# A change to a kernel

A Trainium2 kernel in raw Bass. Each change is traced through the code before it is run; then its result is given, and at the end why.

## The inputs

From the reference program:

~~~python
D_MODEL = 2048
BATCH = 1
SEQ = 256
DEPTH = 2
CHUNK = 64
Q_BLOCK = 128
ROPE_THETA = 10000.0
NORM_EPS = 1e-6
HEAD_NORM_EPS = 1e-5
NEG_INF = -1e30
N_EVEN = (DEPTH + 1) // 2
N_ODD = DEPTH // 2
A_WIDTH = D_MODEL // 2
A_HD = 64
A_HEADS = A_WIDTH // A_HD
A_KV = max(1, A_HEADS // 8)
A_GROUP = A_HEADS // A_KV
SWA_WINDOW = 128
SWA_CHUNKS = SWA_WINDOW // CHUNK
B_WIDTH = D_MODEL - A_WIDTH
B_HD = 128
B_HEADS = B_WIDTH // (2 * B_HD)
C_HEADS = 4
C_DK = D_MODEL // 2 // C_HEADS
C_DV = D_MODEL // C_HEADS
C_RANK = 16
GATE_TAU = 16.0
AB_SIZES = (A_HEADS * A_HD, A_KV * A_HD, A_KV * A_HD, A_WIDTH,
            B_HEADS * 2 * B_HD, B_HEADS * 2 * B_HD, B_WIDTH, B_WIDTH)
AB_IN = sum(AB_SIZES)
AB_MIX = A_WIDTH + B_WIDTH
C_SIZES = (C_HEADS * C_DK, C_HEADS * C_DK, C_HEADS * C_DV, C_HEADS * C_DV, C_RANK)
C_IN = sum(C_SIZES)
C_MIX = C_HEADS * C_DV
kernel_name = "chunk_causal_hybrid_swa_diff_gla"
_drawn_inputs = setup_inputs
def setup_inputs(seed: int = 0) -> dict:
    key = jax.random.key(seed)
    ks = jax.random.split(key, 17)
    f32 = jnp.float32
    nrm = lambda k, shape, s: jax.random.normal(k, shape, f32) * s
    return {
        "x": nrm(ks[0], (BATCH, SEQ, D_MODEL), 1.0),
        "norm_g": 1.0 + nrm(ks[1], (DEPTH, D_MODEL), 0.02),
        "final_g": 1.0 + nrm(ks[2], (D_MODEL,), 0.02),
        "ab_w_in": nrm(ks[3], (N_EVEN, D_MODEL, AB_IN), D_MODEL ** -0.5),
        "ab_w_out": nrm(ks[4], (N_EVEN, AB_MIX, D_MODEL), AB_MIX ** -0.5),
        "a_sinks": nrm(ks[5], (N_EVEN, A_HEADS), 0.5),
        "b_lq1": nrm(ks[6], (N_EVEN, B_HD), 0.1),
        "b_lk1": nrm(ks[7], (N_EVEN, B_HD), 0.1),
        "b_lq2": nrm(ks[8], (N_EVEN, B_HD), 0.1),
        "b_lk2": nrm(ks[9], (N_EVEN, B_HD), 0.1),
        "b_head_g": 1.0 + nrm(ks[10], (N_EVEN, 2 * B_HD), 0.02),
        "c_w_in": nrm(ks[11], (N_ODD, D_MODEL, C_IN), D_MODEL ** -0.5),
        "c_w_gate2": nrm(ks[12], (N_ODD, C_RANK, C_HEADS * C_DK), C_RANK ** -0.5),
        "c_gate_b": nrm(ks[13], (N_ODD, C_HEADS * C_DK), 0.1),
        "c_head_g": 1.0 + nrm(ks[14], (N_ODD, C_DV), 0.02),
        "c_w_out": nrm(ks[15], (N_ODD, C_MIX, D_MODEL), C_MIX ** -0.5),
    }
def setup_inputs(seed=0):
    import zlib
    import numpy as np
    out = dict(_drawn_inputs(seed))
    spreads = {}
    factors = {'final_g': 2.769, 'a_sinks': 8.0, 'b_lk2': 3.085, 'b_head_g': 6.511, 'c_head_g': 6.122}
    for name, (base, spread) in spreads.items():
        noise = np.random.default_rng([zlib.crc32(name.encode()), seed]).standard_normal(out[name].shape)
        drawn = base * np.exp(spread * noise) if base else spread * noise
        out[name] = __import__('jax').numpy.asarray(drawn.astype(out[name].dtype))
    for name, factor in factors.items():
        out[name] = (out[name] * factor).astype(out[name].dtype)
    return out
~~~

## The kernel

This version passes the check below. Parts that the changes do not touch are left out, as marked.

~~~python
import math
from contextlib import ExitStack
import numpy as np
import concourse.bass as bass
from concourse import mybir
F32 = mybir.dt.float32
F32R = mybir.dt.float32r
U32 = mybir.dt.uint32
ALU = mybir.AluOpType
ACT = mybir.ActivationFunctionType
AX_X = mybir.AxisListType.X
P = 128
D = 2048
S = 256
NT = S // P
KT = D // P
CHUNK = 64
A_HD, A_HEADS, A_KV = 64, 16, 2
A_GROUP = A_HEADS // A_KV
B_HD, B_HEADS = 128, 4
B_MAPS = 2 * B_HEADS
C_HEADS, C_DK, C_DV, C_RANK = 4, 256, 512, 16
C_DKS = C_HEADS * C_DK
# ... lines 24 to 28 left out
N = 512
HALVES = 8
UNITS = 4
SPLIT_RING = 4
AQ, AK = 0, A_HEADS * A_HD
AG = AK + 2 * A_KV * A_HD
BQ = AG + D // 2
# ... lines 36 to 46 stand in the diff
POS = {(k, c): p for p, (k, c, _, _, _) in enumerate(BLOCKS, 1)}
_widths = [("ident", P), ("cosA", NT * 32), ("sinA", NT * 32), ("cosB", NT * 64), ("sinB", NT * 64),
# ... lines 49 to 64 left out
    row = np.arange(P)[:, None]
# ... lines 66 to 71 left out
    same = row // CHUNK == col // CHUNK
# ... lines 73 to 77 left out
TASKS = []
def _plan():
    add = TASKS.append
    def tiles(tag, kts=range(KT)):
        for kt in kts:
# ... lines 83 to 94 left out
    for g in range(4):
        add((f"bkT{g}", "act"))
# ... lines 97 to 107 stand in the diff
    for t in range(NT):
        for c in range(2):
            add((f"z{t}{c}", "dve"))
    for name in ("cum0", "rev0", "far0", "cum1", "tail1"):
# ... lines 112 to 124 stand in the diff
        for t in range(NT):
            add((f"OC{h}{t}", "dve" if t else "act"))
    tiles("u")
_plan()
TASK = {name: k for k, (name, _) in enumerate(TASKS)}
# ... lines 130 to 135 stand in the diff
def freed(k):
    return TASKS[k][1], sum(e == TASKS[k][1] for _, e in TASKS[:k + 1])
class Steps:
    def __init__(self, eng, sem):
        self.eng, self.sem, self.n = eng, sem, 0
    def did(self, ins):
        ins.then_inc(self.sem, 1)
        self.n += 1
        return self.n
    def wait(self, n=None):
        self.eng.wait_ge(self.sem, self.n if n is None else n)
def build(nc, x, consts, gains, bhg, chg, final_g, w_ab_in, w_ab_out, w_c_in, w_c_out, sinks, lams,
          gate2, gate_b, out):
    W = {"ab_in": w_ab_in, "ab_out": w_ab_out, "c_in": w_c_in, "c_out": w_c_out}
    with ExitStack() as ctx:
        def sb(name, shape, dt=F32):
            return ctx.enter_context(nc.sbuf_tensor(name, shape, dt))
        def sem(name):
            return ctx.enter_context(nc.semaphore(name))
        xres = sb("xres", [P, NT, D])
# ... lines 156 to 167 left out
        tB = sb("tB", [P, N])
# ... lines 169 to 172 left out
        def area(at, *shape):
            a = arena[:, at:at + int(np.prod(shape))]
            if len(shape) == 1:
                return a
            names = "abcd"[:len(shape)]
            return a.rearrange(f"p ({' '.join(names)}) -> p {' '.join(names)}", **dict(zip(names[1:], shape[1:])))
        aq = area(0, NT, 1024)
        bqT = area(0, B_MAPS, S)
        bq = area(2048, NT, 1024)
        bk = area(4096, NT, 1024)
        pB = area(2048, B_MAPS, 384)
        bv = area(6144, NT, 1024)
# ... lines 185 to 197 stand in the diff
        v = area(0, NT, D)
        zs = area(4096, NT, C_DKS)
        gs = area(6144, NT, C_DKS)
# ... lines 201 to 204 left out
        qeT = area(4096, 8, S)
        keT = area(6144, 8, S)
        a0T = area(8192, 8, P)
        kkT = area(9216, 8, P)
        w1T = area(10240, 8, P)
        qe = area(11264, NT, C_DKS)
        ke = area(13312, NT, C_DKS)
        a0 = area(15360, C_DKS)
        k0 = area(16384, C_DKS)
        w1 = area(17408, C_DKS)
        att = area(11264, C_HEADS, 384)
# ... lines 216 to 221 stand in the diff
        mask = c_("mask")
        mask_a1 = mask.rearrange("p (g c) -> p g c", c=CHUNK)[:, 0:5:2, :]
        mask_t0 = mask[:, 3 * CHUNK:5 * CHUNK]
        mask_b1 = mask[:, CHUNK:5 * CHUNK]
        tri = c_("tri").bitcast(U32)
        at = [0]
# ... lines 228 to 237 left out
        mx_a, neg_a, sum_a, ex_a, r_a, es_a = (sm(NT, A_HEADS) for _ in range(6))
# ... lines 239 to 241 left out
        acc = [[ctx.enter_context(nc.psum_tensor(f"acc{p}{t}", [P, N], F32)) for t in range(NT)] for p in range(2)]
# ... lines 243 to 245 left out
        x_in = [sem(f"x_in{i}") for i in range(4)]
# ... lines 247 to 250 left out
        acc_free = sem("acc_free")
        task_ready = sem("task_ready")
        task_free = {"act": sem("task_free_act"), "dve": sem("task_free_dve")}
# ... lines 254 to 257 left out
        sig_done = sem("sig_done")
        gain_ready = sem("gain_ready")
        lam_summed, lam_exped = sem("lam_summed"), sem("lam_exped")
        max_ready = sem("max_ready")
        exp_a_done, exp_b_done = sem("exp_a_done"), sem("exp_b_done")
        w_ready = sem("w_ready")
# ... lines 264 to 270 stand in the diff
        factor_ready = sem("factor_ready")
        fin = [sem(f"fin{i}") for i in range(3)]
        stored = sem("stored")
        act_step, dve_step = sem("act_step"), sem("dve_step")
        block = ctx.enter_context(nc.Block())
        def width_of(p):
            return BLOCKS[p - 1][4]
        def wait_free(eng, name):
            who, n = freed(TASK[name])
            eng.wait_ge(task_free[who], n)
# ... lines 281 to 297 stand in the diff
                    load(matrix, b * N + col0, N, b + p0)
            ov = out.rearrange("o (t p) n -> (o p) t n", p=P)
            for i, (ts, cols) in enumerate(RESULT):
                sp.wait_ge(fin[i], NT if i == 2 else 1)
                sp.dma_start(ov[:, ts, cols], xres[:, ts, cols]).then_inc(stored, 16)
            sp.wait_ge(stored, 16 * len(RESULT))
        @block.gpsimd
        def _(pool):
# ... lines 306 to 310 left out
            for i in range(4):
                pool.dma_start(lam_in[:, i, :], lams[i].broadcast_to([P, B_HD])).then_inc(small_in, 16)
            for pad in (lrh, lrl):
                nc.gpsimd.memset(pad[:, KT * C_RANK:].bitcast(F32), 0.0).then_inc(lr_pad, 1)
            pool.wait_ge(task_ready, TASK[f"y{KT - 1}"] + 1)
            pool.dma_start(g2[0:C_RANK, :], gate2).then_inc(gate_in, 16)
# ... lines 317 to 323 stand in the diff
        @block.scalar
# ... lines 325 to 331 stand in the diff
                    if j % 2 == 0:
                        act.wait_ge(raw_in[j // 2], 16 * p)
                    if n >= SPLIT_RING:
# ... lines 335 to 341 stand in the diff
            def task(name):
                act.wait_ge(task_ready, TASK[name] + 1)
                return bank(name)
            def stationary(tag, g, kts):
                for kt in kts:
                    A(xTh[:, kt, :], task(f"{tag}{kt}")[:, 0:S], ACT.Copy, scale=gain[:, g, kt:kt + 1]).then_inc(xh_done, 1)
# ... lines 348 to 366 left out
            def copy_out(name, dst):
                A(dst, task(name)[:, :].rearrange("p (a b) -> p a b", b=dst.shape[2]), ACT.Copy).then_inc(task_free["act"], 1)
            exps = []
            for m in range(B_MAPS):
                for t in range(NT):
# ... lines 372 to 376 left out
                          accum_out=sum_b[:, t, m:m + 1]).then_inc(exp_b_done, 1)
                    exps.append(exp_b)
# ... lines 379 to 386 stand in the diff
            def head_norms(k, src, junk, width):
                out = []
                for h in range(4):
                    for t in range(NT):
                        def one(h=h, t=t):
                            if t == 0:
                                wait_free(act, f"O{k}{h}" if k == "B" else f"OC{h}1")
                            square("head", junk, src[:, t, h * width:(h + 1) * width], head[k][0][:, h, t:t + 1])
                        out.append(one)
# ... lines 396 to 412 stand in the diff
                elif kind == "r":
                    sigmoid(p, 1)
                elif kind in ("out0", "out1"):
                    n = sum(b[0] in ("out0", "out1") for b in BLOCKS[:p])
                    for t in range(NT):
                        act.wait_ge(*((acc_free, p + 1) if t else (tile_added, n)))
                        square("row", junkO, xres[:, t, c * N:(c + 1) * N], ssq[1 if kind == "out0" else 2][:, t, c:c + 1])
            def take_scores():
                copy_out("akT", akT)
                for name, dst in (("aqT", aqT), ("bqT", bqT), ("bkT", bkT)):
# ... lines 423 to 439 stand in the diff
                    b = task(f"{name}{c}")
                    for i, (d, scale) in enumerate(dst):
                        ins = A(d[0:rows, c * N:(c + 1) * N], b[0:rows, :], ACT.Exp, scale=scale)
                    ins.then_inc(task_free["act"], 1)
                for name, dst, rows in (("cum0", ((qe[:, 0, :], s), (ke[:, 0, :], -s)), P), ("rev0", ((a0, s),), P),
                                        ("far0", ((k0, s),), CHUNK), ("cum1", ((qe[:, 1, :], s), (ke[:, 1, :], -s)), P),
                                        ("tail1", ((w1, s),), P)):
                    for c in range(2):
# ... lines 448 to 469 stand in the diff
                act.wait_ge(x_in[i], 16)
            for t in range(NT):
# ... lines 472 to 481 stand in the diff
                    take_scores()
                if (kind, c) == ("bg", 0):
# ... lines 484 to 487 left out
                    sqrt(root, mean)
                if (kind, c) == ("v", 1):
# ... lines 490 to 502 stand in the diff
            after_block(NB)
            sqrt(root, mean)
            act.wait_ge(factor_ready, roots[0])
            ts, cols = RESULT[1]
            A(xres[:, 1, cols], xres[:, 1, cols], ACT.Copy, scale=rstd[2][:, 1:2]).then_inc(fin[1], 1)
        @block.vector
        def _(dve):
            V = nc.vector
            steps = Steps(dve, dve_step)
            def halves(p, js, extra=None):
                w = width_of(p)
                for j in js:
                    dve.wait_ge(hi_done, (p - 1) * HALVES + j + 1)
                    V.tensor_tensor(wl[:, j % SPLIT_RING, :, 0:w], raw[:, j // 2, 2 * (j % 2):2 * (j % 2) + 2, 0:w],
                                    wh[:, j % SPLIT_RING, :, 0:w].bitcast(F32), ALU.subtract).then_inc(lo_done, 1)
                    if extra:
                        extra.pop(0)()
                    if (p, j) in TILES_AFTER:
                        stationary(*TILES_AFTER[p, j])
            def task(name):
                dve.wait_ge(task_ready, TASK[name] + 1)
                return bank(name)
            def emptied(ins):
                ins.then_inc(task_free["dve"], 1)
            highs = [0]
            def stationary(tag, g, kts):
                for kt in kts:
                    b = task(f"{tag}{kt}")
                    highs[0] += 1
                    dve.wait_ge(xh_done, highs[0])
                    emptied(V.scalar_tensor_tensor(out=xTl[:, kt, :], in0=b[:, 0:S], scalar=gain[:, g, kt:kt + 1],
                                                   in1=xTh[:, kt, :].bitcast(F32), op0=ALU.mult, op1=ALU.subtract))
            def then(ins):
                steps.did(ins)
                steps.wait()
# ... lines 538 to 579 left out
            def after_block(p):
                kind, c, _, _, _ = BLOCKS[p - 1]
# ... lines 582 to 588 stand in the diff
                    for t in range(NT):
                        for dst, src in zip(table("A", t) + table("B", t), ("cosA", "sinA", "cosB", "sinB")):
# ... lines 591 to 605 stand in the diff
                    for t in range(NT):
                        cos, sin = table(name, t)
                        shape = dict(a=2, c=cos.shape[1])
                        ins = rotate(o[t][:, :].rearrange("p (n a c) -> p n a c", **shape),
# ... lines 610 to 635 left out
                elif kind in ("out0", "out1"):
                    for t in range(NT):
                        ins = V.tensor_tensor(xres[:, t, cols], o[t][:, :], xres[:, t, cols], ALU.add)
                        if t == 0:
                            ins.then_inc(tile_added, 1)
                elif kind == "v":
# ... lines 642 to 649 stand in the diff
                    late = slice(CHUNK, P)
                    ins = V.scalar_tensor_tensor(out=w1[late, cols], in0=o[1][late, :], scalar=rq[late, 1:2],
# ... lines 652 to 657 stand in the diff
                    steps.did(V.scalar_tensor_tensor(out=a0[:, cols], in0=o[0][:, :], scalar=rstd[1][:, 0:1],
# ... lines 659 to 663 left out
                ins.then_inc(acc_free, 1)
            def masked(name, out_, src, mask_, total):
                return V.tensor_tensor_reduce(out=out_, in0=src, in1=mask_, scale=1.0, scalar=-3.0e38, op0=ALU.add,
                                              op1=ALU.max, accum_out=total)
            def take_scores():
# ... lines 669 to 676 stand in the diff
                    steps.did(masked("B", pB[:, m, 0:P], b[:, 0:P], mask_t0, mx_b[:, 0, m:m + 1]))
                    emptied(masked("B", pB[:, m, P:384], b[:, P:384], mask_b1, mx_b[:, 1, m:m + 1]))
                steps.wait()
# ... lines 680 to 687 left out
            for h in range(B_HEADS):
                for t in range(NT):
                    def differ(h=h, t=t):
# ... lines 691 to 698 left out
                        V.scalar_tensor_tensor(out=pB[:, 2 * h, cols], in0=pB[:, 2 * h, cols], scalar=r_b[:, t, 2 * h:2 * h + 1],
# ... lines 700 to 734 stand in the diff
                    for c in range(2):
# ... lines 736 to 739 left out
                    V.scalar_tensor_tensor(out=gs[:, t, :], in0=zs[:, t, :], scalar=-1.0, in1=zs[:, t, :],
                                           op0=ALU.mult, op1=ALU.min).then_inc(nz_ready, 1)
            def log_sigmoid():
                for t in range(NT):
                    dve.wait_ge(ln_done, t + 1)
# ... lines 745 to 754 stand in the diff
                    for t in range(NT):
# ... lines 756 to 759 left out
            def final_gain(c):
                dve.wait_ge(fg_in, 16)
                dve.wait_ge(sq_done, NT * (1 + 4 + c + 1))
                cols = slice(c * N, (c + 1) * N)
# ... lines 764 to 772 stand in the diff
                dve.wait_ge(small_in, 8 * 16)
# ... lines 774 to 776 left out
                V.tensor_copy(gain[:, 3, :].rearrange("p (h k) -> p h k", k=4),
                              hg[:, 2:6].unsqueeze(1).broadcast_to([P, C_HEADS, 4])).then_inc(gain_ready, 1)
# ... lines 779 to 783 left out
                ins.then_inc(lam_summed, 1)
                dve.wait_ge(lam_exped, 1)
                then(V.tensor_tensor(lam, lam_exp[:, 0:1], lam_exp[:, 1:2], ALU.subtract))
                then(V.tensor_scalar(lam, lam, LAMBDA_INIT, None, ALU.add))
# ... lines 788 to 796 stand in the diff
                if (kind, c) == ("bg", 0):
# ... lines 798 to 810 left out
                if (kind, c) == ("r", 0):
# ... lines 812 to 818 stand in the diff
                    log_sigmoid()
# ... lines 820 to 830 left out
        def _(pe):
            MM = nc.tensor.matmul
            def half(p, j, par, w, tag):
# ... lines 834 to 843 left out
                ins.then_inc(half_used, 1)
            def one_block(p, par, tag, w=N, between=None):
                if not isinstance(p, int) or p > 1:
                    pe.wait_ge(acc_free, p - 1)
                for j in range(HALVES):
# ... lines 849 to 856 stand in the diff
            def blocks(kind, cs, tag, between=None):
                for c in cs:
                    p = POS[kind, c]
                    one_block(p, p % 2, tag, between=(between or {}).get(c))
            def begin(name):
                k = TASK[name]
                if k >= BANKS:
                    wait_free(pe, TASKS[k - BANKS][0])
                return bank(name)
            def done(ins):
                ins.then_inc(task_ready, 1)
            def turn(name, sources, rows=P):
                b = begin(name)
                for i, s in enumerate(sources):
                    ins = nc.tensor.transpose(b[:, i * rows:(i + 1) * rows], s, ident[0:rows, 0:rows])
                done(ins)
            def turns(tag, kts):
                for kt in kts:
                    c = kt // 4
                    if tag == "y" and kt < 8:
                        src, k = ya, kt
                        pe.wait_ge(pv_free, NT * A_KV)
                    elif tag == "y":
                        src, k = yb, kt - 8
                        pe.wait_ge(acc_free, POS["bg", c - 2] + 1)
                    elif tag == "h":
                        src, k = xres, kt
                        pe.wait_ge(acc_free, POS["out0", c] + 1)
                    elif tag == "u":
                        src, k = on, kt
                        pe.wait_ge(acc_free, POS["r", c] + 1)
                    else:
                        src, k = xres, kt
                        pe.wait_ge(x_in[c], 16)
                    turn(f"{tag}{kt}", [src[:, t, k * P:(k + 1) * P] for t in range(NT)])
            def change(tag, which):
                def job(i):
                    return lambda: turns(tag, (2 * i, 2 * i + 1))
# ... lines 895 to 904 stand in the diff
            def scores_a(h):
                b = begin(f"SA{h}")
                wait_free(pe, f"aqT{h // 4}")
                rows = slice(A_HD * (h % 2), A_HD * (h % 2) + A_HD)
# ... lines 909 to 931 left out
            pe.wait_ge(acc_free, POS["bv", 1] + 1)
            for h in range(B_HEADS):
                b = begin(f"OB{h}")
                wait_free(pe, f"PB{h}")
                slot, cols = pT[:, h % 4, :], slice(h * S, (h + 1) * S)
# ... lines 937 to 962 stand in the diff
            pe.wait_ge(lr_pad, 2)
# ... lines 964 to 977 left out
            pe.wait_ge(gate_ready, NT)
            for name, t, mat, rows in (("cum0", 0, "cum64", P), ("rev0", 0, "rev64", P), ("far0", 0, "rev128", CHUNK),
# ... lines 980 to 997 stand in the diff
                for t in range(NT):
                    first = t * P
# ... lines 1000 to 1043 left out
~~~

## The check

Each version is built for the chip and then run in the instruction-level simulator with its race detector on. The run must end, and the outputs must be finite and agree with the reference within bounds. A version can fail by a data race, a semaphore race, a deadlock, NaN or inf, wrong values, a read of memory that it has not written, or a refusal by the build. The simulator fills memory that was never written with NaN and refuses most reads of bytes that still belong to an earlier tile.

## Change 1, to the kernel above

~~~diff
--- before.py
+++ after.py
@@ -36,11 +36,11 @@
 BK, BV, BG = BQ + 1024, BQ + 2048, BQ + 3072
 CQ, CK, CV, CR = 0, C_DKS, 2 * C_DKS, 2 * C_DKS + C_HEADS * C_DV
 CLR = CR + C_HEADS * C_DV
-BLOCKS = [("kv", 0, "ab_in", AK, 2 * A_KV * A_HD)]
-BLOCKS += [(k, c, "ab_in", at + N * c, N) for k, at in (("aq", AQ), ("bq", BQ), ("bk", BK), ("ag", AG), ("bv", BV), ("bg", BG)) for c in range(2)]
+BLOCKS = [("aq", 0, "ab_in", AQ, N), ("kv", 0, "ab_in", AK, 2 * A_KV * A_HD), ("aq", 1, "ab_in", AQ + N, N)]
+BLOCKS += [(k, c, "ab_in", at + N * c, N) for k, at in (("bq", BQ), ("bk", BK), ("ag", AG), ("bv", BV), ("bg", BG)) for c in range(2)]
 BLOCKS += [("out0", c, "ab_out", N * c, N) for c in range(4)]
 BLOCKS += [("v", c, "c_in", CV + N * c, N) for c in range(4)]
-BLOCKS += [(k, c, "c_in", at + N * c, N) for k, at in (("q", CQ), ("k", CK)) for c in range(2)]
+BLOCKS += [(k, c, "c_in", at + N * c, N) for k, at in (("k", CK), ("q", CQ)) for c in range(2)]
 BLOCKS += [("r", c, "c_in", CR + N * c, N) for c in range(4)]
 BLOCKS += [("out1", c, "c_out", N * c, N) for c in range(4)]
 NB = len(BLOCKS)
@@ -97,11 +97,13 @@
     for m in range(B_MAPS):
         add((f"SB{m}", "dve"))
     for h in range(B_HEADS):
-        add((f"PB{h}", "dve"))
+        add((f"PB{h}", "act" if h % 2 else "dve"))
     for h in range(B_HEADS):
-        add((f"OB{h}", "act"))
-    for h in range(A_HEADS):
-        add((f"PA{h}", "act" if h % 2 else "dve"))
+        add((f"OB{h}", "dve" if h % 2 else "act"))
+    for i in range(A_HEADS // 2):
+        if i % 4 == 0:
+            add((f"PC{i // 4}", "act" if i else "dve"))
+        add((f"PA{i}", "dve" if i % 2 else "act"))
     tiles("y")
     tiles("h")
     add(("lr", "dve"))
@@ -112,13 +114,14 @@
         for c in range(2):
             add((f"{name}{c}", "act"))
     for g in range(4):
-        add((f"qeT{g}", "act"))
-    for g in range(4):
-        add((f"keT{g}", "dve" if g % 2 else "act"))
+        add((f"keT{g}", "act"))
     for g in range(2):
         add((f"a0T{g}", "act"))
-        add((f"w1T{g}", "dve"))
     add(("k0T", "act"))
+    for g in range(4):
+        add((f"qeT{g}", "dve"))
+    for g in range(2):
+        add((f"w1T{g}", "act"))
     for h in range(C_HEADS):
         add((f"SC{h}", "dve"))
     for h in range(C_HEADS):
@@ -130,6 +133,7 @@
 BANKS = 4
 TURN = [(0, i + 1) for i in range(6)] + [(1, 2), (1, 3)]
 TAKE = [(b + (j + 4) // HALVES, (j + 4) % HALVES) for b, j in TURN]
+EARLY = 3
 CHANGES = [("y", 1, POS["bg", 1]), ("h", 2, POS["out0", 3]), ("u", 3, POS["r", 3])]
 TILES_AFTER = {(last + b, j): (tag, g, (2 * i, 2 * i + 1)) for tag, g, last in CHANGES for i, (b, j) in enumerate(TAKE)}
 RESULT = [(slice(0, 1), slice(0, 3 * N)), (slice(1, 2), slice(0, 3 * N)), (slice(0, NT), slice(3 * N, D))]
@@ -185,13 +189,14 @@
         ya = area(8192, NT, 1024)
         aqT = area(10240, 8, S)
         bkT = area(10240, B_MAPS, S)
-        pT = area(10240, 4, 384)
+        pT = area(10240, 4, 512)
+        pC = [area(at, 4, P) for at in (5120, 5632)]
         pA = area(12288, A_HEADS, 320)
         yb = area(0, NT, 1024)
-        junkB = area(18304, S)
+        junkB = area(18560, S)
         akT = area(17408, A_KV, S)
-        av = area(17920, 3, P)
-        akr = area(18304, NT, A_KV, 2, A_HD)
+        av = area(17920, 5, P)
+        akr = area(16896, NT, A_KV, 2, A_HD)
         lam_in = area(6144, 4, B_HD)
         junk0 = area(12288, D)
         junkO = area(18304, N)
@@ -216,6 +221,9 @@
         on = area(12800, NT, D)
         junkC = area(16896, N)
         fg = area(4096, D)
+        def map_a(h, t):
+            cut = P if h % 2 == 0 else 320 - P
+            return pA[:, h, 0:cut] if t == h % 2 else pA[:, h, cut:320]
         def c_(name):
             return cst[:, CONST_AT[name][0]:CONST_AT[name][1]]
         ident = c_("ident")
@@ -264,7 +272,7 @@
         pt_used = sem("pt_used")
         pv_free = sem("pv_free")
         lr_pad, lr_hi, lr_split = sem("lr_pad"), sem("lr_hi"), sem("lr_split")
-        nz_ready, ln_done, gate_ready = sem("nz_ready"), sem("ln_done"), sem("gate_ready")
+        nz_ready, ez_done, ln_done, gate_ready = sem("nz_ready"), sem("ez_done"), sem("ln_done"), sem("gate_ready")
         ident_in, gain_in = sem("ident_in"), sem("gain_in")
         att_zero = sem("att_zero")
         tile_added = sem("tile_added")
@@ -281,17 +289,19 @@
         @block.sync
         def _(sp):
             xv = x.rearrange("o (t p) n -> (o p) t n", p=P)
-            for i in range(4):
-                sp.dma_start(xres[:, :, i * N:(i + 1) * N], xv[:, :, i * N:(i + 1) * N]).then_inc(x_in[i], 16)
             def load(matrix, first, width, p):
                 rows = W[matrix].rearrange("o (u k p) n -> (o p) u k n", p=P, k=4)
                 for u in range(UNITS):
-                    if not isinstance(p, int):
+                    if isinstance(p, int) and p == 1:
+                        sp.dma_start(xres[:, :, u * N:(u + 1) * N], xv[:, :, u * N:(u + 1) * N]).then_inc(x_in[u], 16)
+                    else:
                         sp.wait_ge(lo_done, (p - 2) * HALVES + (2 * u + 2))
                     cols = slice(first, first + width) if isinstance(first, int) else bass.ds(first, width)
                     sp.dma_start(raw[:, u, :, 0:width], rows[:, u, :, cols]).then_inc(raw_in[u], 16)
-            load("ab_in", AK, 2 * A_KV * A_HD, 1)
-            for kind, blocks in (("aq", 2), ("bq", 4), ("ag", 2), ("bv", 4), ("out0", 4), ("v", 4), ("q", 4), ("r", 4), ("out1", 4)):
+            load("ab_in", AQ, N, 1)
+            load("ab_in", AK, 2 * A_KV * A_HD, 2)
+            load("ab_in", AQ + N, N, 3)
+            for kind, blocks in (("bq", 4), ("ag", 2), ("bv", 4), ("out0", 4), ("v", 4), ("k", 2), ("q", 2), ("r", 4), ("out1", 4)):
                 p0 = POS[kind, 0]
                 _, _, matrix, col0, _ = BLOCKS[p0 - 1]
                 with sp.Fori(0, blocks) as b:
@@ -317,7 +327,7 @@
             pool.dma_start(gb, gate_b.broadcast_to([P, C_DKS])).then_inc(gate_in, 16)
             pool.dma_start(lrw.rearrange("p (k r) -> p k r", r=C_RANK),
                            w_c_in.rearrange("o (k p) n -> (o p) k n", p=P)[:, :, CLR:CLR + C_RANK]).then_inc(gate_in, 16)
-            pool.wait_ge(task_ready, TASK["keT0"] + 1)
+            pool.wait_ge(task_ready, TASK["w1T1"] + 1)
             nc.gpsimd.memset(att, 0.0).then_inc(att_zero, 1)
             pool.wait_ge(task_ready, TASK[f"SC{C_HEADS - 1}"] + 1)
             pool.dma_start(fg, final_g.broadcast_to([P, D])).then_inc(fg_in, 16)
@@ -325,7 +335,7 @@
         def _(act):
             A = nc.scalar.activation
             steps = Steps(act, act_step)
-            def halves(p, js, extra=None):
+            def halves(p, js, extra=None, each=4):
                 w = width_of(p)
                 for j in js:
                     n = (p - 1) * HALVES + j
@@ -335,7 +345,7 @@
                         act.wait_ge(half_used, n - SPLIT_RING + 1)
                     A(wh[:, j % SPLIT_RING, :, 0:w], raw[:, j // 2, 2 * (j % 2):2 * (j % 2) + 2, 0:w],
                       ACT.Copy).then_inc(hi_done, 1)
-                    for _ in range(min(4, len(extra or ()))):
+                    for _ in range(min(each, len(extra or ()))):
                         extra.pop(0)()
                     if (p, j) in TILES_AFTER:
                         stationary(*TILES_AFTER[p, j])
@@ -379,8 +389,7 @@
             for h in range(A_HEADS):
                 for t in range(NT):
                     def exp_a(h=h, t=t):
-                        cols = slice(0, P) if t == 0 else slice(P, 320)
-                        A(pA[:, h, cols], pA[:, h, cols], ACT.Exp, bias=neg_a[:, t, h:h + 1], scale=A_HD ** -0.5,
+                        A(map_a(h, t), map_a(h, t), ACT.Exp, bias=neg_a[:, t, h:h + 1], scale=A_HD ** -0.5,
                           accum_out=sum_a[:, t, h:h + 1]).then_inc(exp_a_done, 1)
                     exps.append(exp_a)
             exps.append(lambda: A(ex_a, es_a, ACT.Exp).then_inc(exp_a_done, 1))
@@ -396,17 +405,11 @@
                 return out
             norms_b = head_norms("B", yb, junkB, 2 * B_HD)
             norms_c = head_norms("C", on, junkC, C_DV)
-            def pt_out(name, n):
-                b = task(name)
-                if n >= 2 * B_HEADS:
-                    act.wait_ge(pt_used, n - 2 * B_HEADS + 1)
-                elif n >= B_HEADS:
-                    act.wait_ge(task_ready, TASK[f"OB{n - B_HEADS}"] + 1)
-                A(pT[:, n % 4, 0:S], b[:, 0:S], ACT.Copy)
-                A(pT[0:CHUNK, n % 4, S:384], b[0:CHUNK, S:384], ACT.Copy).then_inc(task_free["act"], 1)
+            def map_out(name, dst, w=N):
+                A(dst, task(name)[:, 0:w], ACT.Copy).then_inc(task_free["act"], 1)
             def after_block(p):
                 kind, c, _, _, _ = BLOCKS[p - 1]
-                if kind == "kv":
+                if p == 1:
                     sqrt(root, mean)
                 elif kind in ("ag", "bg"):
                     sigmoid(p, 0)
@@ -423,17 +426,21 @@
                     for g in range(4):
                         copy_out(f"{name}{g}", dst[:, 2 * g:2 * g + 2, :])
             def take_values():
-                for h in range(B_HEADS):
+                for h in (1, 3):
+                    map_out(f"PB{h}", pT[:, h, 0:384], 384)
+                for h in (0, 2):
                     copy_out(f"OB{h}", yb[:, :, h * S:(h + 1) * S])
-                for h in range(1, A_HEADS, 2):
-                    pt_out(f"PA{h}", B_HEADS + h)
-            def log_gates():
-                for t in range(NT):
-                    act.wait_ge(nz_ready, t + 1)
-                    steps.did(A(gs[:, t, :], gs[:, t, :], ACT.Exp))
-                for t in range(NT):
-                    steps.wait(steps.n - NT + 1 + t)
-                    A(gs[:, t, :], gs[:, t, :], ACT.Ln, bias=1.0).then_inc(ln_done, 1)
+                for i in range(0, A_HEADS // 2, 2):
+                    if i == 4:
+                        copy_out("PC1", pC[1])
+                    map_out(f"PA{i}", pT[:, i % 4, :])
+            def exp_gate(t):
+                act.wait_ge(nz_ready, t + 1)
+                A(gs[:, t, :], gs[:, t, :], ACT.Exp).then_inc(ez_done, 1)
+            def log_gate(t):
+                act.wait_ge(ez_done, t + 1)
+                A(gs[:, t, :], gs[:, t, :], ACT.Ln, bias=1.0).then_inc(ln_done, 1)
+            log_gates = [lambda f=f, t=t: f(t) for f in (exp_gate, log_gate) for t in range(NT)]
             def decays():
                 s = 1.0 / GATE_TAU
                 def exp(name, c, *dst, rows=P):
@@ -448,22 +455,20 @@
                         exp(name, c, *dst, rows=rows)
             def take_gla():
                 for g in range(4):
-                    copy_out(f"qeT{g}", qeT[:, 2 * g:2 * g + 2, :])
-                for g in (0, 2):
                     copy_out(f"keT{g}", keT[:, 2 * g:2 * g + 2, :])
                 for g in range(2):
                     b = task(f"a0T{g}")[:, :].rearrange("p (k c) -> p k c", c=P)
                     A(a0T[:, 4 * g:4 * g + 4, 0:CHUNK], b[:, :, 0:CHUNK], ACT.Copy)
                     A(kkT[:, 4 * g:4 * g + 4, CHUNK:P], b[:, :, CHUNK:P], ACT.Copy).then_inc(task_free["act"], 1)
-                A(kkT[:, :, 0:CHUNK], task("k0T")[:, :].rearrange("p (k c) -> p k c", c=CHUNK), ACT.Copy).then_inc(task_free["act"], 1)
+                copy_out("k0T", kkT[:, :, 0:CHUNK])
+                for g in range(2):
+                    copy_out(f"w1T{g}", w1T[:, 4 * g:4 * g + 4, :])
                 for h in range(C_HEADS):
                     A(on[:, 0, h * C_DV:(h + 1) * C_DV], task(f"OC{h}0")[:, :], ACT.Copy).then_inc(task_free["act"], 1)
             act.dma_start(cst[:, 0:P], consts[:, 0:P]).then_inc(ident_in, 16)
             act.dma_start(gain[:, 0, :], gains[0]).then_inc(gain_in, 16)
             act.wait_ge(gain_in, 16)
-            stationary("x", 0, range(4))
-            halves(1, (0, 1))
-            for j in range(2, HALVES):
+            for j in range(HALVES):
                 stationary("x", 0, (2 * j, 2 * j + 1))
                 halves(1, (j,))
             for i in range(4):
@@ -472,10 +477,10 @@
                 square("row", junk0, xres[:, t, :], ssq[0][:, t, 0:1])
             for p in range(2, NB + 1):
                 kind, c, _, _, _ = BLOCKS[p - 1]
-                extra = {"bv": exps, "bg": norms_b, "r": norms_c}.get(kind)
-                halves(p, range(4), extra if (kind, c) not in (("bv", 0), ("bg", 0), ("r", 0)) else None)
+                extra = {"bv": exps, "bg": norms_b, "r": norms_c}.get(kind, log_gates if (kind, c) == ("v", 3) else None)
+                halves(p, range(EARLY), extra if (kind, c) not in (("bv", 0), ("bg", 0), ("r", 0), ("v", 3)) else None)
                 after_block(p - 1)
-                if (kind, c) == ("aq", 0):
+                if (kind, c) == ("aq", 1):
                     act.wait_ge(lam_summed, 1)
                     A(lam_exp, lam_sum, ACT.Exp).then_inc(lam_exped, 1)
                 if (kind, c) == ("bv", 0):
@@ -490,13 +495,11 @@
                     act.wait_ge(gate_in, 48)
                     act.wait_ge(lr_pad, 1)
                     A(lrh[:, 0:KT * C_RANK], lrw, ACT.Copy).then_inc(lr_hi, 1)
-                if (kind, c) == ("v", 3):
-                    log_gates()
-                if (kind, c) == ("q", 0):
+                if (kind, c) == ("k", 0):
                     decays()
                 if (kind, c) == ("r", 0):
                     take_gla()
-                halves(p, range(4, 8), extra)
+                halves(p, range(EARLY, HALVES), extra, each=1 if kind == "v" else 4)
                 if (kind, c) in (("bg", 0), ("r", 0)):
                     k = "B" if kind == "bg" else "C"
                     sqrt(head[k][2], head[k][1])
@@ -582,7 +585,7 @@
                 cols = slice(c * N, (c + 1) * N)
                 dve.wait_ge(half_used, HALVES * p)
                 o = acc[p % 2]
-                if kind == "kv":
+                if p == 1:
                     dve.wait_ge(sq_done, NT)
                     row_norm(0)
                     dve.wait_ge(consts_in, 16)
@@ -591,15 +594,21 @@
                             half = dst.shape[1]
                             steps.did(V.tensor_scalar(dst, c_(src)[:, t * half:(t + 1) * half], rstd[0][:, t:t + 1], None, ALU.mult))
                     steps.wait()
+                if kind == "kv":
                     for t in range(NT):
                         cos, sin = table("A", t)
                         then(rotate(o[t][:, 0:P].rearrange("p (n a c) -> p n a c", n=A_KV, a=2),
                                     akr[:, t, :, 0, :].rearrange("p n (a c) -> p n a c", a=2), cos, sin))
                         steps.did(V.tensor_copy(akr[:, t, :, 1, :], akr[:, t, :, 0, :]))
-                    for rows, src, kt in ((slice(0, P), (0, slice(0, P)), 0), (slice(0, CHUNK), (0, slice(CHUNK, P)), 1),
-                                          (slice(CHUNK, P), (1, slice(0, CHUNK)), 1), (slice(0, CHUNK), (1, slice(CHUNK, P)), 2)):
+                    early, late = slice(0, CHUNK), slice(CHUNK, P)
+                    every = slice(0, P)
+                    places = [(every, (0, every), 0), (early, (0, late), 1), (late, (1, early), 1), (every, (1, every), 2),
+                              (early, (1, late), 3), (late, (0, late), 4)]
+                    steps.did(V.memset(av[late, 3, :], 0.0))
+                    steps.did(V.memset(av[early, 4, :], 0.0))
+                    for i, (rows, src, kt) in enumerate(places):
                         ins = V.tensor_scalar(av[rows, kt, :], o[src[0]][src[1], P:2 * P], rstd[0][src[1], src[0]:src[0] + 1], None, ALU.mult)
-                        if kt != 2:
+                        if i < len(places) - 1:
                             steps.did(ins)
                 elif kind in ("aq", "bq", "bk"):
                     name, dst = ("A", aq) if kind == "aq" else ("B", bq if kind == "bq" else bk)
@@ -642,8 +651,6 @@
                     for t in range(NT):
                         ins = V.tensor_scalar(v[:, t, cols], o[t][:, :], rstd[1][:, t:t + 1], None, ALU.mult)
                 elif kind == "q":
-                    if c == 0:
-                        wait_free(dve, "tail11")
                     for t in range(NT):
                         steps.did(V.scalar_tensor_tensor(out=qe[:, t, cols], in0=o[t][:, :], scalar=rq[:, t:t + 1],
                                                          in1=qe[:, t, cols], op0=ALU.mult, op1=ALU.mult))
@@ -652,6 +659,8 @@
                                                  in1=w1[late, cols], op0=ALU.mult, op1=ALU.mult)
                 elif kind == "k":
                     early = slice(0, CHUNK)
+                    if c == 0:
+                        wait_free(dve, "tail11")
                     for t in range(NT):
                         steps.did(V.scalar_tensor_tensor(out=ke[:, t, cols], in0=o[t][:, :], scalar=rstd[1][:, t:t + 1],
                                                          in1=ke[:, t, cols], op0=ALU.mult, op1=ALU.mult))
@@ -669,8 +678,8 @@
                 g3 = dict(c=CHUNK)
                 for h in range(A_HEADS):
                     b = task(f"SA{h}")
-                    steps.did(masked("A", pA[:, h, 0:P], b[:, 0:P], mask_t0, mx_a[:, 0, h:h + 1]))
-                    emptied(masked("A", pA[:, h, P:320].rearrange("p (g c) -> p g c", **g3),
+                    steps.did(masked("A", map_a(h, 0), b[:, 0:P], mask_t0, mx_a[:, 0, h:h + 1]))
+                    emptied(masked("A", map_a(h, 1).rearrange("p (g c) -> p g c", **g3),
                                    b[:, P:320].rearrange("p (g c) -> p g c", **g3), mask_a1, mx_a[:, 1, h:h + 1]))
                 for m in range(B_MAPS):
                     b = task(f"SB{m}")
@@ -700,35 +709,32 @@
                                                in1=tC[:, 0:w], op0=ALU.mult, op1=ALU.subtract).then_inc(w_ready, 1)
                         dve.wait_ge(w_ready, NT * h + t + 1)
                     jobs.append(differ)
-            def pt_out(name, n):
-                b = task(name)
-                if n >= 2 * B_HEADS:
-                    dve.wait_ge(pt_used, n - 2 * B_HEADS + 1)
-                elif n >= B_HEADS:
-                    dve.wait_ge(task_ready, TASK[f"OB{n - B_HEADS}"] + 1)
-                if n >= B_HEADS:
-                    V.tensor_copy(pT[:, n % 4, 0:S], b[:, 0:S])
-                    emptied(V.tensor_copy(pT[0:CHUNK, n % 4, S:384], b[0:CHUNK, S:384]))
-                else:
-                    emptied(V.tensor_copy(pT[:, n % 4, :], b[:, 0:384]))
+            def map_out(name, dst, w=N):
+                emptied(V.tensor_copy(dst, task(name)[:, 0:w]))
+            def outputs_a(g):
+                dve.wait_ge(pt_used, A_GROUP // 2 * (g + 1))
+                for t in range(NT):
+                    then(V.tensor_tensor(tB[:, :].rearrange("p (h d) -> p h d", d=A_HD),
+                                         acc[g][t][:, :].rearrange("p (h d) -> p h d", d=A_HD),
+                                         r_a[:, t, g * A_GROUP:(g + 1) * A_GROUP].unsqueeze(2).broadcast_to([P, A_GROUP, A_HD]),
+                                         ALU.mult))
+                    y = ya[:, t, g * N:(g + 1) * N]
+                    V.tensor_tensor(y, y, tB[:, :], ALU.mult).then_inc(pv_free, 1)
+                    dve.wait_ge(pv_free, NT * g + t + 1)
             def take_values():
-                for h in range(B_HEADS):
-                    pt_out(f"PB{h}", h)
-                for h in range(0, A_HEADS, 2):
-                    pt_out(f"PA{h}", B_HEADS + h)
+                for h in (0, 2):
+                    map_out(f"PB{h}", pT[:, h, 0:384], 384)
                 dve.wait_ge(exp_a_done, NT * A_HEADS + 1)
                 then(V.tensor_tensor(r_a, sum_a, ex_a, ALU.add))
                 then(V.reciprocal(r_a, r_a))
-                for g in range(A_KV):
-                    dve.wait_ge(pt_used, A_GROUP * (g + 1))
-                    for t in range(NT):
-                        then(V.tensor_tensor(tB[:, :].rearrange("p (h d) -> p h d", d=A_HD),
-                                             acc[g][t][:, :].rearrange("p (h d) -> p h d", d=A_HD),
-                                             r_a[:, t, g * A_GROUP:(g + 1) * A_GROUP].unsqueeze(2).broadcast_to([P, A_GROUP, A_HD]),
-                                             ALU.mult))
-                        y = ya[:, t, g * N:(g + 1) * N]
-                        V.tensor_tensor(y, y, tB[:, :], ALU.mult).then_inc(pv_free, 1)
-                        dve.wait_ge(pv_free, NT * g + t + 1)
+                for h in (1, 3):
+                    emptied(V.tensor_copy(yb[:, :, h * S:(h + 1) * S], task(f"OB{h}")[:, :].rearrange("p (t c) -> p t c", c=S)))
+                map_out("PC0", pC[0].rearrange("p a b -> p (a b)"))
+                for i in range(1, A_HEADS // 2, 2):
+                    map_out(f"PA{i}", pT[:, i % 4, :])
+                    if i == 5:
+                        outputs_a(0)
+                outputs_a(1)
             def take_gate_inputs():
                 dve.wait_ge(gate_in, 48)
                 for t in range(NT):
@@ -745,10 +751,8 @@
                     V.scalar_tensor_tensor(out=gs[:, t, :], in0=zs[:, t, :], scalar=0.0, in1=gs[:, t, :],
                                            op0=ALU.min, op1=ALU.subtract).then_inc(gate_ready, 1)
             def take_gla():
-                for g in (1, 3):
-                    emptied(V.tensor_copy(keT[:, 2 * g:2 * g + 2, :], task(f"keT{g}")[:, :].rearrange("p (k c) -> p k c", c=S)))
-                for g in range(2):
-                    emptied(V.tensor_copy(w1T[:, 4 * g:4 * g + 4, :], task(f"w1T{g}")[:, :].rearrange("p (k c) -> p k c", c=P)))
+                for g in range(4):
+                    emptied(V.tensor_copy(qeT[:, 2 * g:2 * g + 2, :], task(f"qeT{g}")[:, :].rearrange("p (k c) -> p k c", c=S)))
                 dve.wait_ge(att_zero, 1)
                 for h in range(C_HEADS):
                     b = task(f"SC{h}")
@@ -764,9 +768,7 @@
                 return V.tensor_tensor(xres[:, :, cols], xres[:, :, cols],
                                        fg[:, cols].unsqueeze(1).broadcast_to([P, NT, N]), ALU.mult)
             V.memset(small[:, 399:400], 0.0).then_inc(acc_free, 1)
-            stationary("x", 0, range(4))
-            halves(1, (0, 1))
-            for j in range(2, HALVES):
+            for j in range(HALVES):
                 stationary("x", 0, (2 * j, 2 * j + 1))
                 halves(1, (j,))
             def prepare():
@@ -788,9 +790,9 @@
             for p in range(2, NB + 1):
                 kind, c, _, _, _ = BLOCKS[p - 1]
                 extra = {("bv", 1): jobs, ("bg", 0): norms_b, ("r", 0): norms_c}.get((kind, c))
-                halves(p, range(4), extra if kind == "bv" else None)
+                halves(p, range(EARLY), extra if kind == "bv" else None)
                 after_block(p - 1)
-                if (kind, c) == ("aq", 0):
+                if (kind, c) == ("aq", 1):
                     prepare()
                 if (kind, c) == ("bv", 0):
                     take_scores()
@@ -812,7 +814,7 @@
                     take_gla()
                 if kind == "out1" and c >= 2:
                     steps.did(final_gain(c - 2))
-                halves(p, range(4, 8), extra if kind == "bv" else None)
+                halves(p, range(EARLY, HALVES), extra if kind == "bv" else None)
                 if extra and kind != "bv":
                     extra.pop(0)()
                 if (kind, c) == ("v", 3):
@@ -849,8 +851,8 @@
                     half(p, j, par, w, tag)
                     if between and j in between:
                         between[j]()
-            def pairs(kind, n, tag):
-                p0 = POS[kind, 0]
+            def pairs(kind, c, n, tag):
+                p0 = POS[kind, c]
                 with pe.Fori(0, n) as i:
                     for k in range(2):
                         one_block(i * 2 + (p0 + k), (p0 + k) % 2, tag)
@@ -895,10 +897,11 @@
                 return {j: job(i) for i, (b, j) in enumerate(TURN) if b == which}
             pe.wait_ge(ident_in, 16)
             turns("x", range(4))
-            one_block(1, 1, "x", width_of(1),
-                      {j: (lambda j=j: turns("x", (2 * j + 4, 2 * j + 5))) for j in range(6)})
+            one_block(1, 1, "x", between={j: (lambda j=j: turns("x", (2 * j + 4, 2 * j + 5))) for j in range(6)})
+            one_block(2, 0, "x", width_of(2))
             pe.wait_ge(consts_in, 16)
-            pairs("aq", 4, "x")
+            pairs("aq", 1, 3, "x")
+            blocks("ag", (1,), "x")
             turn("akT", [akr[:, t, g, :, :].rearrange("p a d -> p (a d)") for g in range(A_KV) for t in range(NT)])
             def turn_heads(name, g, src):
                 turn(f"{name}{g}", [src[:, t, h * P:(h + 1) * P] for h in (2 * g, 2 * g + 1) for t in range(NT)])
@@ -937,26 +940,33 @@
                 MM(b[:, 0:S], slot[:, 0:P], bv[:, 0, cols], start=True, stop=True)
                 MM(b[:, S:2 * S], slot[:, P:S], bv[:, 0, cols], start=True, stop=False)
                 done(MM(b[:, S:2 * S], slot[:, S:384], bv[:, 1, cols], start=False, stop=True))
-            def values_a(h):
-                wait_free(pe, f"PA{h}")
-                g, slot = h // A_GROUP, pT[:, (B_HEADS + h) % 4, :]
-                cols = slice((h % A_GROUP) * A_HD, (h % A_GROUP + 1) * A_HD)
+            def values_a(i):
+                wait_free(pe, f"PA{i}")
+                g = i // 4
+                wait_free(pe, f"PC{g}")
                 vals = av[:, :, g * A_HD:(g + 1) * A_HD]
-                MM(acc[g][0][:, cols], slot[:, 0:P], vals[:, 0, :], start=True, stop=True)
-                MM(acc[g][1][:, cols], slot[:, P:S], vals[:, 1, :], start=True, stop=False)
-                MM(acc[g][1][:, cols], slot[0:CHUNK, S:384], vals[0:CHUNK, 2, :], start=False, stop=True).then_inc(pt_used, 1)
+                for e in range(2):
+                    slot = pT[:, i % 4, e * S:(e + 1) * S]
+                    cols = slice((2 * i + e) % A_GROUP * A_HD, ((2 * i + e) % A_GROUP + 1) * A_HD)
+                    t0, t1 = (slot[:, 0:P], slot[:, P:S]) if e == 0 else (slot[:, P:S], slot[:, 0:P])
+                    MM(acc[g][0][:, cols], t0, vals[:, 0, :], start=True, stop=True)
+                    MM(acc[g][1][:, cols], t1, vals[:, 1 + e, :], start=True, stop=False)
+                    ins = MM(acc[g][1][:, cols], pC[g][:, i % 4, :], vals[:, 3 + e, :], start=False, stop=True)
+                ins.then_inc(pt_used, 1)
             pe.wait_ge(exp_a_done, NT * A_HEADS)
             ahead = 2
-            for h in range(A_HEADS + ahead):
-                if h < A_HEADS:
-                    b = begin(f"PA{h}")
-                    nc.tensor.transpose(b[:, 0:P], pA[:, h, 0:P], ident)
-                    nc.tensor.transpose(b[:, P:S], pA[:, h, P:S], ident)
-                    done(nc.tensor.transpose(b[0:CHUNK, S:384], pA[:, h, S:320], ident))
-                if h >= ahead:
-                    values_a(h - ahead)
+            pA2 = pA.rearrange("p (i e) c -> p i (e c)", e=2)
+            for i in range(A_HEADS // 2 + ahead):
+                if i < A_HEADS // 2:
+                    if i % 4 == 0:
+                        turn(f"PC{i // 4}", [pA2[:, k, S:S + P] for k in range(i, i + 4)])
+                    turn(f"PA{i}", [pA2[:, i, first:first + P] for first in (0, P, S + P, S + 2 * P)])
+                if i >= ahead:
+                    values_a(i - ahead)
+            pe.wait_ge(pv_free, NT)
+            blocks("bg", (0,), "x")
             pe.wait_ge(pv_free, NT * A_KV)
-            blocks("bg", range(2), "x", {1: change("y", 0)})
+            blocks("bg", (1,), "x", {1: change("y", 0)})
             blocks("out0", range(4), "y", {0: change("y", 1), 3: change("h", 0)})
             blocks("v", range(2), "h", {0: change("h", 1)})
             pe.wait_ge(lr_split, 1)
@@ -980,18 +990,20 @@
                                        ("cum1", 1, "cum64", P), ("tail1", 1, "tail", P)):
                 for c in range(2):
                     done(MM(begin(f"{name}{c}")[0:rows, :], c_(mat), gs[:, t, c * N:(c + 1) * N], start=True, stop=True))
-            pairs("q", 2, "h")
-            for g in range(4):
-                turn_heads("qeT", g, qe)
+            pairs("k", 0, 2, "h")
             pe.wait_ge(acc_free, POS["k", 1] + 1)
             for g in range(4):
                 turn_heads("keT", g, ke)
             for g in range(2):
-                for name, src in (("a0T", a0), ("w1T", w1)):
-                    turn(f"{name}{g}", [src[:, k * P:(k + 1) * P] for k in range(4 * g, 4 * g + 4)])
+                turn(f"a0T{g}", [a0[:, k * P:(k + 1) * P] for k in range(4 * g, 4 * g + 4)])
             turn("k0T", [k0[0:CHUNK, k * P:(k + 1) * P] for k in range(8)], rows=CHUNK)
+            pe.wait_ge(acc_free, POS["q", 1] + 1)
+            for g in range(4):
+                turn_heads("qeT", g, qe)
+            for g in range(2):
+                turn(f"w1T{g}", [w1[:, k * P:(k + 1) * P] for k in range(4 * g, 4 * g + 4)])
             wait_free(pe, "w1T1")
-            wait_free(pe, "k0T")
+            wait_free(pe, "qeT3")
             for h in range(C_HEADS):
                 b = begin(f"SC{h}")
                 ks = (2 * h, 2 * h + 1)
~~~

### Trace

1. Hunks in order.
   - BLOCKS: aq0, kv, aq1; k before q.
   - Tasks: PB, OB and the PA pairs split between engines, new PC0/PC1, GLA order keT, a0T, k0T, qeT, w1T.
   - EARLY = 3.
   - Arena: pT 4x512, pC at 5120/5632, junkB 18560, av of 5 slots, akr at 16896; `map_a`; `ez_done`.
   - SP: x loads interleaved with block 1, new load order. Pool: att memset waits on w1T1.
   - ACT: `each`, `exp_a` through `map_a`, `map_out`, gates as extras, decays moved to k0.
   - DVE: kv branch with padded av, tail11 wait moved to k, `outputs_a`, `take_gla`.
   - PE: blocks 1 to 9, paired PA with PC, bg split, k then q.

2. Block positions. aq0=1, kv=2, aq1=3, bq 4-5, bk 6-7, ag 8-9, bv 10-11, bg 12-13. `pairs("aq", 1, 3, "x")` runs 3..8 and `blocks("ag", (1,), "x")` runs 9. SP loads 1, 2, 3, then bq four (4..7), ag two, bv four. For k/q, `pairs("k", 0, 2, "h")` gives k0, k1, q0, q1, and SP loads `("k", 2), ("q", 2)`. Widths agree: block 2 is 256 wide everywhere. For p=2, SP waits `lo_done >= 2u+2`, so raw is free. Consistent.

3. Start-up. ACT and DVE run stationary(2j, 2j+1), then half j. PE turns x0-3, half 0, x4-5 and so on. x4 needs x0 freed, which happens at j=0. No cycle. On DVE `if p == 1` does the norm and tables with `steps.wait()`, and block 1 then falls into the "aq" branch, so the tables precede their use. ACT's `sqrt` at `p == 1` matches. Lambda at (aq,1): DVE raises `lam_summed` after block 2, and ACT waits having issued three halves of block 3; block 2's halves are already out.

4. EARLY against TURN. PE turns y12 after half 2 of out0 block 0 and needs `acc_free` for bg1. DVE and ACT emit halves 0..2, then `after_block`, so three halves suffice. y13's bank needs y9, taken at (1,1); y14 and y15 need y10 and y11, taken at (1,2). It closes exactly.

5. Does the new akr clash with pA? akr is 16896..17408, inside pA (12288..17408), heads 14 and 15. akT's transposes read akr; DVE writes pA only after `task_ready` for SA, later on PE. By the Trainium skill's TensorE page matmuls complete in program order, and a transpose is a matmul there, so the read is over. akT starts at 17408, av is 17920..18560 and junkB 18560..18816: `norms_b` no longer touches live av. junkO overlaps av only from out0 on, after `values_a`.

6. Paired map layout. Within a pair's 640 columns: even t0 0:128, even t1 128:320, odd t1 320:512, odd t0 512:640. PA transposes start at 0, 128, 384, 512; PC takes 256:384, which is even t1's last chunk on partitions 0-63 and odd t1's first on 64-127. Values: t1 keys are chunks 1, 2, 3. Even uses av[1] = chunks 1,2 plus av[3] = chunk 3 over zeros. Odd uses av[2] = chunks 2,3 plus av[4] = zeros over chunk 1. `t0, t1` swap for e=1, matching 384 and then 512. The sums are right, and both padding halves are memset. Does the other head's half of pC contaminate? It is finite and multiplied by zero.

7. Is pC free? 5120..6144 lies in bk's t1 half, read by bkT turns long before; pB ends at 5120 and bv begins at 6144. pT columns up to 512 per slot fill 10240..12288, formerly bkT, read by SB. PC0 and PC1 are written whole, four 128 blocks each, and `values_a` waits on `PC{g}`.

8. The removed `pt_used` waits. PA4 overwrites slot 0, read by values_a(0). PE issues values_a(0) at i=2 and PA4 at i=4; ACT waits for PA4's `task_ready`, which in-order completion places after values_a(0). PA7 overwrites slot 3: values_a(3) is issued at i=5 and PA7 at i=7. PA0..3 over PB's maps: PA0 follows all OB matmuls. Ordered.

9. Consumer order against `freed` counts. ACT's list is PB1, PB3, OB0, OB2, PA0, PA2, PC1, PA4, PA6, and its code does exactly that. DVE's is PB0, PB2, OB1, OB3, PC0, PA1, PA3, PA5, PA7, the same as its code. Banks: PC0 waits OB0, PA0 OB1, PA1 OB2, PA2 OB3, PA3 PC0, PC1 PA0, PA7 PC1.
   Can `outputs_a(0)` hang? It needs `pt_used >= 4`, that is values_a(3), which wants PA3 and PC0, both freed before PA5. values_a(7) wants PA7, copied after outputs_a(0). outputs_a(1) needs 8. No cycle. `exp_a_done` 33: 49 closures, with 5x4 slots in bv0 and 32 in bv1, so all are issued.

10. PSUM. outputs_a(0) reads acc[0] while PE writes acc[1], different banks. bg0 is p=12, acc[0], guarded by `pv_free >= NT`; bg1 is acc[1], guarded by NT * A_KV. Within acc[g][1] each head's start matmul is followed at once by its accumulate, so a cleared bank cannot lose an open sum; the Trainium skill's PSUM page makes that the hazard.

11. yb. DVE now writes heads 1 and 3 and ACT 0 and 2. `head_norms` calls `wait_free(act, "OB{h}")`, which resolves to the right engine's semaphore.

12. Gates. `log_gates` holds four closures, popped at j=3..6 of v3: exp0, exp1, ln0, ln1, each ln behind `ez_done`. DVE's call producing `nz_ready` is in omitted lines; formerly ACT also stopped with four halves issued, so its position is no stricter. decays runs at k0 after three halves, which the ring allows because v3 is finished.

13. GLA. `tail11` is waited in k c=0, first now, and DVE order covers q. Task order on PE equals the plan. ACT: keT0-3, a0T, k0T, w1T; DVE: qeT0-3, SC. qeT0 waits keT3; PE's `acc_free` for q1 comes from DVE at r0, which needs only ACT halves 0..2. keT overwrites gs after the cum matmuls read it. att's memset overlaps qe; w1T1 is issued after every qeT, so that read is done. Before SC, `w1T1` covers the earlier ACT copies and `qeT3` the DVE ones. Nothing left open.

14. Weighing. No fault was found. The riskiest new access is PA4 overwriting pT slot 0 without `pt_used`; `act.wait_ge(task_ready, TASK[name] + 1)` closes it, because PA4 follows values_a(0) on PE. Remaining doubt lies in omitted lines. The forecast is a pass.

Verdict before the run: it passes the check (chance of passing: 83 in 100).

### Result

The version passed the check.

## Why change 1 passed

A near version failed with a data race:

~~~text
PsumBankConflict: PSUM bank conflict (core 0): PE WRITE(acc01) and the earlier PE WRITE(acc01) both use PSUM bank 1, partitions 0-31, and nothing orders them: the earlier instruction is PE instruction #1231 and engine PE is only synchronized with PE instructions through #1220. PSUM collision: two Tensor Engine matmuls from different row tiles (stationary operands at SBUF partitions 0 and 64, tiling mode 64x128) write the same PSUM bank quadrant (partitions 0-127 and 0-127) without ordering. The PE array runs different row tiles of one tiling mode concurrently; on trn2 this is NRT error 1004 (PSUM_COLLISION) at 4 or more fp32 columns per matmul and silently wrong sums at 1-2 columns.
[cut]
~~~

From that version to this one:

~~~diff
--- before.py
+++ after.py
@@ -194,7 +194,7 @@
         pA = area(12288, A_HEADS, 320)
         yb = area(0, NT, 1024)
-        junkB = area(18432, S)
+        junkB = area(18560, S)
         akT = area(17408, A_KV, S)
-        av = area(17920, 4, P)
+        av = area(17920, 5, P)
         akr = area(16896, NT, A_KV, 2, A_HD)
         lam_in = area(6144, 4, B_HD)
@@ -604,5 +604,7 @@
                     every = slice(0, P)
                     places = [(every, (0, every), 0), (early, (0, late), 1), (late, (1, early), 1), (every, (1, every), 2),
-                              (early, (1, late), 3), (late, (0, late), 3)]
+                              (early, (1, late), 3), (late, (0, late), 4)]
+                    steps.did(V.memset(av[late, 3, :], 0.0))
+                    steps.did(V.memset(av[early, 4, :], 0.0))
                     for i, (rows, src, kt) in enumerate(places):
                         ins = V.tensor_scalar(av[rows, kt, :], o[src[0]][src[1], P:2 * P], rstd[0][src[1], src[0]:src[0] + 1], None, ALU.mult)
@@ -947,9 +949,8 @@
                     slot = pT[:, i % 4, e * S:(e + 1) * S]
                     cols = slice((2 * i + e) % A_GROUP * A_HD, ((2 * i + e) % A_GROUP + 1) * A_HD)
-                    rows = slice(e * CHUNK, (e + 1) * CHUNK)
                     t0, t1 = (slot[:, 0:P], slot[:, P:S]) if e == 0 else (slot[:, P:S], slot[:, 0:P])
                     MM(acc[g][0][:, cols], t0, vals[:, 0, :], start=True, stop=True)
                     MM(acc[g][1][:, cols], t1, vals[:, 1 + e, :], start=True, stop=False)
-                    ins = MM(acc[g][1][:, cols], pC[g][rows, i % 4, :], vals[rows, 3, :], start=False, stop=True)
+                    ins = MM(acc[g][1][:, cols], pC[g][:, i % 4, :], vals[:, 3 + e, :], start=False, stop=True)
                 ins.then_inc(pt_used, 1)
             pe.wait_ge(exp_a_done, NT * A_HEADS)
~~~

The place that could most easily have broken is the partial key chunk of `values_a` (chunk 3 for the even head, chunk 1 for the odd one), where both heads of a pair add into `acc[g][1]`. In the near version the operands were `pC[g][rows, i % 4, :]` and `vals[rows, 3, :]`, with rows 0 to 63 for e=0 and 64 to 127 for e=1. Those are two row tiles writing the same bank. The message names acc01, stationary partitions 0 and 64 and mode 64x128; the pair is likely the two heads' accumulating matmuls, since only the earlier instruction, #1231, is named.

Here the line reads `MM(acc[g][1][:, cols], pC[g][:, i % 4, :], vals[:, 3 + e, :], start=False, stop=True)`: all 128 partitions, so no second row tile. `V.memset(av[late, 3, :], 0.0)` and `V.memset(av[early, 4, :], 0.0)` make the other head's rows contribute zero, `av` grows to five slots, and `junkB` at 18560 starts where `av` ends.

The deciding rule is in the message and agrees with the Trainium skill's PSUM page: different row tiles may not write one bank unordered. Queue order on PE does not suffice. The kernel before the change used only `slot[0:CHUNK, S:384]`, row tile 0 alone, for its partial chunk.

The trace in hindsight. The forecast was right. Step 6 decided it: it followed the paired columns, the av[3] and av[4] padding, and the zeros that cancel the other head. It took this only as arithmetic; neither it nor step 10, which asked about cleared bits in `acc[g][1]`, named the row tiles that the full-height operands avoid.

No step's conclusion proved false. Only the words "no longer" in step 5 mislead: before the change `av` ended at 18304, where `junkB` began, so `norms_b` did not touch it then either.

Step 12 rested on left-out lines for where DVE raises `nz_ready`; step 14 named that doubt. The pass shows that in the simulator the gate closures neither hang nor race. The pT reuse that step 14 ranked riskiest also ran clean there. No chip run is shown.

To carry over. When a change lets matmuls with fewer than 128 contraction rows accumulate into one PSUM bank quadrant, check each operand's start partition: in one tiling mode, starts at 0 and 64 are different row tiles, and PE program order does not order their writes.
